# A change to a kernel

A Trainium2 kernel in raw Bass. Each change is traced through the code before it is run; then its result is given, and at the end why.

## The inputs

From the reference program:

~~~python
D_MODEL = 1024
BATCH = 1
SEQ = 256
DEPTH = 2
DEC_BATCH = 8
DEC_SEQ = 1
PAST_LEN = 2048
PAGE_SIZE = 128
N_EVEN = (DEPTH + 1) // 2
N_ODD = DEPTH // 2
GLA_HEADS = 4
GLA_DV = D_MODEL // 2 // GLA_HEADS
GLA_DK = GLA_DV // 2
GLA_KW = GLA_HEADS * GLA_DK
GLA_VW = GLA_HEADS * GLA_DV
GLA_GATE_RANK = 16
GLA_TAU = 16.0
GLA_CHUNK = 16
CONV_CH = D_MODEL // 2
CONV_WIDTH = 31
IN0_SIZES = (GLA_KW, GLA_KW, GLA_VW, GLA_VW, GLA_GATE_RANK, 2 * CONV_CH)
IN0_WIDTH = sum(IN0_SIZES)
MIX0_WIDTH = GLA_VW + CONV_CH
POOL_WINDOWS = (2, 4, 8, 16)
POOL_GROUPS = len(POOL_WINDOWS)
POOL_GC = D_MODEL // POOL_GROUPS
POOL_BUF = max(POOL_WINDOWS) - 1
MOE_GROUPS = 4
MOE_EXPERTS = 4
MOE_TOPK = 2
MOE_FF = 512
ALPHA = (2 * DEPTH) ** 0.25
BETA = (8 * DEPTH) ** -0.25
LN_EPS = 1e-5
kernel_name = "hybrid_gla_conformer_pool_hmoe_step"
~~~

The reference program's inputs, by name, type and shape:

~~~text
x_prompt: float32 [1, 256, 1024]
x_sample: float32 [8, 1, 1024]
state_gla: float32 [1, 8, 4, 64, 128]
state_conv: float32 [1, 8, 30, 512]
state_pool: float32 [1, 8, 15, 1024]
c_prompt: float32 [1, 1024]
c_sample: float32 [8, 1024]
w_ada: float32 [2, 2, 1024, 3072]
b_ada: float32 [2, 2, 3072]
ln_g: float32 [2, 2, 1024]
ln_b: float32 [2, 2, 1024]
w_in_even: float32 [1, 1024, 2576]
w_a2: float32 [1, 16, 256]
b_a: float32 [1, 256]
gla_norm_g: float32 [1, 512]
conv_w: float32 [1, 31, 512]
conv_b: float32 [1, 512]
conv_ln_g: float32 [1, 512]
conv_ln_b: float32 [1, 512]
w_out_even: float32 [1, 1024, 1024]
w_grp_pool: float32 [1, 4, 256, 256]
pool_scale: float32 [1, 1024]
w_out_odd: float32 [1, 1024, 1024]
w_coarse: float32 [2, 1024, 4]
b_coarse: float32 [2, 4]
w_fine: float32 [2, 4, 1024, 4]
b_fine: float32 [2, 4, 4]
w_gate: float32 [2, 4, 4, 1024, 512]
w_up: float32 [2, 4, 4, 1024, 512]
w_down: float32 [2, 4, 4, 512, 1024]
~~~

## The kernel

This version passes the check below. Parts that the changes do not touch are left out, as marked.

~~~python
from contextlib import ExitStack
import numpy as np
import concourse.bass as bass
from concourse import mybir
F32 = mybir.dt.float32
I32 = mybir.dt.int32
BF16 = mybir.dt.bfloat16
ALU = mybir.AluOpType
ACT = mybir.ActivationFunctionType
AX_X = mybir.AxisListType.X
P = 128
D = 1024
KD = D // P
SEQ = 256
NS = 8
T = SEQ + NS
TT = 3
# ... lines 18 to 38 left out
V_LNG, V_LNB, V_BA, V_GN, V_CB, V_CLG, V_CLB, V_PS, V_CW = 96, 128, 160, 162, 166, 170, 174, 178, 186
V_ALL = V_CW + TAPS * CC
K_ID, K_ONE, K_TRI = 0, 128, 256
# ... lines 42 to 125 left out
    def sync(self, back=0):
        if len(self.done) > back:
            self.eng.wait_ge(*self.done[-1 - back])
def build(nc, I, O):
    with ExitStack() as ctx:
# ... lines 131 to 139 left out
        vec = sb("vec", [P, V_ALL])
        x = sb("x", [P, KD, T])
        t1 = sb("t1", [P, KD, T])
        htm = sb("htm", [P, TT, D])
        stat = sb("stat", [P, T])
# ... lines 145 to 149 left out
        lgt = con[0:20, K_MASK + D:K_MASK + D + TT * P]
# ... lines 151 to 155 left out
        acc, t2, h = (big[:, a:a + KD * T].rearrange("p (k t) -> p k t", k=KD)
# ... lines 157 to 175 left out
        hf, t1f, t2f, af = (b[:, :, :].rearrange("p k t -> p (k t)") for b in (h, t1, t2, acc))
        dE = t1f[:, 0:4 * SEQ]
        qt = af[:, 0:4 * SEQ].rearrange("p (a t) -> p a t", a=2)
# ... lines 179 to 181 left out
        vtm = af[:, 0:2 * FF].rearrange("p (a n) -> p a n", a=2)
        vstm = af[:, 2 * FF:3 * FF]
        cs = af[:, 0:2 * D].rearrange("p (a n) -> p a n", a=2)
        conv_prod = part(2 * FF).rearrange("p (a n) -> p a n", a=2)
        wrep = part(FF)
        alr = stat[:, :]
# ... lines 188 to 190 left out
        tapped = [la2[:, 0, 0:SEQ], la2[:, 1, 0:SEQ], part(SEQ), af[:, 1536:1536 + SEQ], af[:, 1536 + SEQ:1536 + 2 * SEQ]]
# ... lines 192 to 204 left out
        pbuf = con[:, K_MASK:K_MASK + D]
# ... lines 206 to 214 left out
        both = part(2 * TT * C).rearrange("p (i t c) -> p i t c", i=2, t=TT)
# ... lines 216 to 242 left out
        outb = htm
# ... lines 244 to 246 left out
        epsb = sb("epsb", [P, 1])
        rowsA = t2f[:, 0:3 * P].rearrange("p (a n) -> p a n", a=3)
        ident = con[:, K_ID:K_ID + P]
        ones = con[:, K_ONE:K_ONE + P]
        tri = con[:, K_TRI:K_TRI + P]
        tokens = con[:, K_TOKENS:K_TOKENS + SEQ + 4 * NS]
        banks = ctx.enter_context(nc.psum_tensor("bank", [P, 8, 512], F32))
        bank = [banks[:, i, :] for i in range(8)]
# ... lines 255 to 274 left out
        GROUP_TILES = [2 * g + c for g in GROUPS for c in range(2)]
        s_con, s_rows, s_x, s_c, s_small, s_state = map(sem, (
            "constants_in", "vectors_in", "x_in", "c_in", "small_in", "state_in"))
        s_mix1 = sem("mixer1_small_in")
        s_con2 = sem("masks_in")
        s_conv = sem("conv_small_in")
        s_final = sem("final_rows_in_out")
# ... lines 282 to 292 stand in the diff
        s_out = sem("stored")
        act_n, dve_n, pool_n = sem("act_steps"), sem("dve_steps"), sem("pool_steps")
        ev = {}
        def E(name):
            if name not in ev:
                ev[name] = sem(name)
            return ev[name]
# ... lines 300 to 324 left out
        def bcast(ap, shape):
            return ap.broadcast_to(shape)
# ... lines 327 to 345 left out
        LN_BASE = [0, KD, 2 * KD + 1, 3 * KD + 1]
        VEC_ROWS = []
        for col, t, r0, name in ((0, 0, 0, "b_ada"), (V_LNG, 1, 0, "ln_g"), (V_LNB, 1, 32, "ln_b"),
# ... lines 349 to 355 left out
        def ln_gain(idx, k):
            return vec[:, V_LNG + KD * idx + k:V_LNG + KD * idx + k + 1]
        def ln_bias(idx, k):
            return vec[:, V_LNB + KD * idx + k:V_LNB + KD * idx + k + 1]
# ... lines 360 to 372 left out
        def tap(j, c):
            return vec[:, V_CW + j * CC + c:V_CW + j * CC + c + 1]
# ... lines 375 to 379 left out
        def _(sp):
# ... lines 381 to 397 left out
            def fill_half(l, e, half):
                ks = slice(KD // 2 * half, KD // 2 * (half + 1))
# ... lines 400 to 443 left out
            sp.wait_ge(E("tm_tr"), 2 * TT)
# ... lines 445 to 483 left out
            sp.wait_ge(E("tm_tr"), 4 * TT)
            fill_expert(1, 0, 2)
            unit_free(sp, (1, 2, 2))
            fill_expert(1, 2, 2)
            unit_free(sp, (1, 3, 0))
            fill_expert(1, 3, 0)
            fill_rest(1)
            for i, n in enumerate(("ln_g", "ln_b")):
# ... lines 492 to 502 stand in the diff
            pending = []
            def keep_warm(n, b):
                for _ in range(n):
                    mm(bank[b][:, 0:2 * P], ident, con[:, 0:2 * P], start=True, stop=True)
            def ada_unit(i, columns=True):
                if i == 0:
# ... lines 509 to 513 left out
                for k in range(KD):
                    for hf in range(2):
                        r = 64 * (k % 2) + 32 * hf
                        last = mm(ada_rows_bank(i)[r:r + 32, 0:2 * P], cT[:, 9 * k:9 * k + 32], w[:, k, 2 * P * hf:2 * P * (hf + 1)],
# ... lines 518 to 522 left out
            def ada_columns():
# ... lines 524 to 531 left out
                for b in range(2):
                    o = ada_bank(i)[:, 36 * n:36 * (n + 1)].rearrange("p (h b w) -> p b h w", h=2, b=2)[:, b]
                    last = mm(o, ada_rows[:, i % 2, P * b:P * (b + 1)], fold, start=True, stop=True)
                last.then_inc(E("ada_tr"), 1)
            def column_sums(name, src, dst):
                n = len(src)
                for i in range(n):
                    last = mm(dst, ones, src[i], start=(i == 0), stop=(i == n - 1))
                last.then_inc(E(name), 1)
            def partial_sums(dst, src, tiles, first):
                for q, m in enumerate(tiles):
                    last = mm(dst[C * q:C * (q + 1), :], ones[:, 0:C], src[:, m, :], start=first is not False, stop=not first,
                              tile_position=(0, C * q))
                return last
            def spread_sum(n, dst, name):
                pe.wait_ge(E("ln_part_copied"), n)
                mm(dst, ones, ln_part[:, :], start=True, stop=True).then_inc(E(name), 1)
            def layer_norm_sum(idx, half):
                pe.wait_ge(E("ln_r"), LN_BASE[idx] + 4 * half + 4)
# ... lines 551 to 553 left out
            def layer_norm_sum_x(idx):
                keep_warm(3, 7)
                for half in range(2):
                    pe.wait_ge(E("ln_r"), LN_BASE[idx] + 4 * half + 5)
                    last = partial_sums(MEAN_PART[idx], x, range(4 * half, 4 * half + 4), not half)
                last.then_inc(E("ln_part_done"), 1)
            def layer_norm_mean(idx):
                spread_sum(2 * idx + 1, LN_SUM[idx], "ln_sum")
            def layer_norm_var(idx):
                for half in range(2):
                    pe.wait_ge(E("ln_sq"), 4 * idx + 2 * half + 2)
                    last = partial_sums(VAR_PART[idx], t2, range(4 * half, 4 * half + 4), not half)
                last.then_inc(E("ln_part_done"), 1)
            def layer_norm_spread(idx):
                spread_sum(2 * idx + 2, LN_VAR[idx], "ln_var")
            def token_major(use, src):
                for t in range(TT):
                    n = min(P, T - t * P)
                    for hf in range(2):
                        b = bank[2 * t + hf]
                        for m in range(4):
                            last = tr(b[0:n, P * m:P * (m + 1)], src[:, 4 * hf + m, t * P:t * P + n], ident)
                        last.then_inc(E("tm_tr"), 1)
            def token_major_out():
                def turn_x(t, k):
                    n = min(P, T - t * P)
                    return tr(XT[t][:, k // 4, P * (k % 4):P * (k % 4 + 1)], x[:, k, t * P:t * P + n], ident)
                for hf in range(2):
                    for k in range(4 * hf, 4 * hf + 4):
                        pe.wait_ge(E("ln_r"), LN_BASE[3] + k + 1 + hf)
                        last = turn_x(0, k)
                        if k == 4 * hf + 3:
                            last.then_inc(E("tm_tr"), 1)
# ... lines 587 to 596 stand in the diff
                        pe.wait_ge(E("h_samples"), 2 * l + 1)
                        for i in range(KD):
                            last = mm(LOGITS_S[l], wr[:, l, i, :], h[:, i, SEQ:T], start=(i == 0), stop=(i == KD - 1))
                        last.then_inc(E("route_logits"), 1)
                    h_ready(pe, 2 * l, k)
                    last = mm(LOGITS[l][:, 0:SEQ], wr[:, l, k, :], h[:, k, 0:SEQ], start=(k == 0), stop=(k == KD - 1))
                last.then_inc(E("route_logits"), 1)
                pe.wait_ge(E("route_lg"), 2 * l + 2)
                for t in range(TT):
                    last = tr(ROUTE[:, 20 * t:20 * t + 20], lgt[:, P * t:P * (t + 1)], ident[0:20, 0:20])
                last.then_inc(E("route_logits"), 1)
            def ranks(l):
# ... lines 609 to 611 left out
                mm(RANKS, tri, flat, start=True, stop=False)
                mm(RANKS[:, 2 * EXPERTS:3 * EXPERTS], ident, con[:, K_NONE:K_NONE + EXPERTS], start=False, stop=False)
                mm(RANKS[:, 3 * EXPERTS:], ones[0:NS, :], flat[0:NS, 2 * EXPERTS:3 * EXPERTS], start=False, stop=False)
                mm(RANKS[:, EXPERTS:3 * EXPERTS], ones, flat[:, 0:2 * EXPERTS], start=False, stop=False)
                for t in range(2, TT + 1):
                    last = mm(RANKS[:, EXPERTS * t:], ones, flat[:, 0:EXPERTS * (TT + 1 - t)], start=False, stop=(t == TT))
                last.then_inc(E("route_ranks"), 1)
            def moe(l):
                m = M[l]
                def gather(n):
                    pe.wait_ge(m["picked"], n)
                    for t in range(TT):
                        for q in range(4):
                            last = mm(GATH[C * q:C * (q + 1), :].rearrange("p (k i) -> p k i", k=KD), pk[:, t, :],
# ... lines 626 to 628 left out
                def tables():
                    pe.wait_ge(m["hots_ready"], l + 1)
                    for n in range(2 * TT):
                        i, t = divmod(n, TT)
                        for q in range(4):
                            last = mm(TABS[C * q:C * (q + 1), 0:2 * NCH], hot_r[:, i, t, :],
# ... lines 635 to 637 left out
                def gate_up(wgu, ks):
                    for k in ks:
                        for q in range(4):
                            cols = wgu[:, :, FF * k:FF * (k + 1)].rearrange("p a (j q i) -> p q a j i", j=KF, q=4)[:, q]
                            last = mm(GU[C * q:C * (q + 1), :].rearrange("p (a j i) -> p a j i", a=2, j=KF),
# ... lines 643 to 645 left out
                def down(wd):
                    for q in range(4):
                        for dq in range(4):
                            last = mm(Y[C * dq:C * (dq + 1), :], hidt[:, C * q:C * (q + 1)],
# ... lines 650 to 652 left out
                def clear_sums(*which):
                    nothing, finite = ysb.bitcast(BF16), con[:, 0:2 * P].bitcast(BF16)
                    for b in which:
                        n = 2 * NS * 4 if b == 6 else 2 * SEQ
                        mm(bank[b][:, 0:n], nothing[:, 0:P], finite[:, 0:n], start=True, stop=False)
# ... lines 658 to 660 left out
                def sample_sums(final=False):
                    for q in range(4):
                        last = mm(SAMPLES[C * q:C * (q + 1), :], sct[:, SEQ:], ysb[:, DK * q:DK * (q + 1)], start=False, stop=final,
                                  tile_position=(0, C * q))
                    return last
                def scatter(final=False):
                    for b in range(2):
                        for dq in range(4):
                            r = slice(C * dq, C * (dq + 1))
                            last = mm(SUM[2 * dq + b], ysb[r, P * b:P * (b + 1)], sct[r, 0:SEQ], start=False, stop=final and b == 1,
# ... lines 671 to 718 left out
                tr(SAMPLES_T, smp, ident).then_inc(m["samples_turned"], 1)
            pe.wait_ge(s_con, 16)
            pe.wait_ge(E("silu_c"), 1)
            for k in range(KD):
                last = tr(bank[5][:, 9 * k:9 * k + 9], cs[0:9, 0, P * k:P * (k + 1)], ident[0:9, 0:9])
# ... lines 724 to 726 left out
            for i, n in enumerate((96, 90, 124)):
                o = (0, 96, 186)[i]
                last = tr(bank[4][:, o:o + n], rowsA[0:n, i, :], ident[0:n, 0:n])
            last.then_inc(E("opening_tr"), 1)
            pe.wait_ge(s_x, 32)
            for k in range(KD):
                if k >= 4:
                    pe.wait_ge(E("x_copied"), k - 3)
                for t in range(TT):
                    n = min(P, T - t * P)
                    last = tr(bank[k % 4][:, t * P:t * P + n], htm[0:n, t, P * k:P * (k + 1)], ident[0:n, 0:n])
# ... lines 738 to 858 left out
            mm(bank[5][:, 0:HEADS * NS], ones, t1[:, 0:4, SEQ:T], start=True, stop=True).then_inc(E("norm_sums"), 1)
# ... lines 860 to 863 left out
            mm(bank[3][:, 0:T], ones, ln_part[:, :], start=True, stop=True).then_inc(E("norm_sums"), 1)
            pe.wait_ge(E("norm_sq"), 1)
            partial_sums(bank[0][:, 0:T], t2, range(HEADS), None).then_inc(E("norm_sums"), 1)
            pe.wait_ge(E("norm_sq"), 3)
            partial_sums(bank[4][:, 0:T], t2[:, CC:], range(CC), None).then_inc(E("norm_sums"), 1)
            ada_columns()
            pe.wait_ge(E("cn_part_copied"), 2)
            mm(bank[4][:, 0:T], ones, ln_part[:, :], start=True, stop=True).then_inc(E("norm_sums"), 1)
# ... lines 872 to 940 left out
            for i, m in enumerate(GROUP_TILES):
                g, hf = m // 2, m % 2
# ... lines 943 to 974 left out
        def _(act):
            fn = nc.scalar.activation
            A = Steps(act, act_n)
# ... lines 978 to 1029 left out
            def taps(n0, n1):
                for n in range(n0, n1):
                    c, j = SHARED[n]
                    if n == 2 * TAPS:
                        A(fn(extra, glu[:, c, j:j + SEQ], ACT.Identity, scale=tap(j, c)), E("tapped"))
                        continue
                    if j == 0:
                        act.wait_ge(E("z_copied_d"), 3 + c)
                        A(fn(t1[:, 4 + c, 0:SEQ], glu[:, c, 0:SEQ], ACT.Identity, scale=tap(0, c),
                             bias=vec[:, V_CB + c:V_CB + c + 1]), E("tapped"))
# ... lines 1040 to 1042 left out
                    A(fn(tapped[n % TAPPED], glu[:, c, j:j + SEQ], ACT.Identity, scale=tap(j, c)), E("tapped"))
# ... lines 1044 to 1061 left out
            A(fn(dE[:, 0:2 * SEQ], dE[:, 0:2 * SEQ], ACT.Exp), E("kl_exp"))
# ... lines 1063 to 1080 left out
            def warm_up(func):
                i = next(warmed)
                A(fn(warm[:, i:i + 1], epsb[:, :], func))
            warm_up(ACT.Sqrt)
# ... lines 1085 to 1087 left out
            A(fn(t2[:, 0:4, :], t1[:, 0:4, :], ACT.Square), E("norm_sq"))
            for p in range(2):
                act.wait_ge(E("norm_c"), p + 2)
                c = slice(4 + 2 * p, 6 + 2 * p)
                A(fn(t2[:, c, :], t1[:, c, :], ACT.Square), E("norm_sq"))
            act.wait_ge(E("norm_sums"), 4)
            A(fn(rstd4, bank[0][:, 0:T], ACT.Sqrt, scale=1.0 / DV, bias=epsb[:, 0:1]), E("norm_std"))
# ... lines 1095 to 1097 left out
            A(fn(stat[:, :], bank[4][:, 0:T], ACT.Sqrt, scale=1.0 / (C * FF), bias=epsb[:, 0:1]), E("norm_std"))
            warm_up(ACT.Silu)
            for c in range(CC):
                act.wait_ge(E("cn_hat"), c // 2 + 1)
                A(fn(acc[:, 4 + c, :], t1[:, 4 + c, :], ACT.Silu, scale=vec[:, V_CLG + c:V_CLG + c + 1],
                     bias=vec[:, V_CLB + c:V_CLB + c + 1]), E("cn_silu"))
            for i in range(6, 9):
                ada_unit(i)
            def layer_norm(idx, units=()):
# ... lines 1107 to 1109 left out
                for p in range(4):
                    act.wait_ge(E("ln_c"), 4 * idx + p + 1)
                    A(fn(t2[:, 2 * p:2 * p + 2, :], t1[:, 2 * p:2 * p + 2, :], ACT.Square), E("ln_sq"))
# ... lines 1113 to 1116 left out
                act.wait_ge(E("ln_var"), idx + 1)
                A(fn(stat[:, :], LN_VAR[idx], ACT.Sqrt, scale=1.0 / (C * D), bias=epsb[:, 0:1]), E("ln_std"))
# ... lines 1119 to 1121 left out
                for m in range(ACT_TILES):
                    act.wait_ge(E("ln_n"), 4 * idx + m // 2 + 1)
                    A(fn(h[:, m, 0:SEQ], t1[:, m, 0:SEQ], ACT.Identity, scale=ada[:, s, KD + m, 0:1],
                         bias=ada[:, s, m, 0:1]), E("ln_h"))
                if idx == 1:
                    act.wait_ge(E("ln_n"), 4 * idx + 4)
                    ada_unit(16)
                    for i, m in enumerate(GROUP_TILES):
                        A(fn(x[:, m, :], t1[:, m, :], ACT.Identity, scale=ln_scaled[:, 0, KD + m:KD + m + 1],
                             bias=ln_scaled[:, 1, KD + m:KD + m + 1]), E("x_copied"))
                        if i == 3:
                            ada_unit(17)
            def token_major(use, dst, t):
                n = min(P, T - t * P)
                for hf in range(2):
                    act.wait_ge(E("tm_tr"), 6 * use + 2 * t + hf + 1)
                    copy(dst[0:n, t, :].rearrange("p (k m i) -> p m k i", k=KD, m=KD)[:, 4 * hf:4 * (hf + 1)],
                         bank[2 * t + hf][0:n, :].rearrange("p (m i k) -> p m k i", m=4, k=KD), E("tm_a"))
            def routing_logits(l):
                act.wait_ge(E("logits_zeroed"), l + 1)
                act.wait_ge(E("route_logits"), 3 * l + 2)
                A(fn(lgt[:, 0:SEQ], LOGITS[l], ACT.Identity, bias=br[:, l:l + 1]), E("route_lg"))
            def routing_exp(l, i):
                act.wait_ge(E("route_d"), 2 * l + i)
                A(fn(small[5 * i - 4], small[5 * i - 5], ACT.Exp), E("route_e"))
            def moe(l):
# ... lines 1148 to 1150 left out
                with act.Fori(0, total) as g:
                    g1 = act.snap(g + 1)
                    act.wait_ge(m["gu_done"], g1)
                    fn(silu, GU[:, 0:P], ACT.Silu).then_inc(m["silu_done"], 1)
                    act.wait_ge(m["down_done"], g1)
                    act.wait_ge(m["scattered"], g1)
                    fn(ysb, Y, ACT.Copy).then_inc(m["y_copied"], 1)
# ... lines 1158 to 1168 left out
            warm_up(ACT.Sqrt)
# ... lines 1170 to 1173 left out
            warm_up(ACT.Sqrt)
# ... lines 1175 to 1178 left out
            for i, m in enumerate(GROUP_TILES):
                act.wait_ge(E("grp_done"), i + 1)
                A(fn(t2[:, m, :], bank[4 + i % 4][:, 0:T], ACT.Identity, scale=vec[:, V_PS + m:V_PS + m + 1]),
                  E("grp_copied"))
            ada_unit(18)
            ada_unit(19)
            warm_up(ACT.Sqrt)
            layer_norm(2, (20, 21))
# ... lines 1187 to 1197 stand in the diff
            S = Steps(dve, dve_n)
            def tt(out, a, b, op, signal=None):
                return S(v.tensor_tensor(out, a, b, op), signal)
            def ts(out, a, s1, s2, op0, op1, signal=None):
                return S(v.tensor_scalar(out, a, s1, s2, op0, op1), signal)
            def stt(out, a, s, b, op0, op1, signal=None):
                return S(v.scalar_tensor_tensor(out=out, in0=a, scalar=s, in1=b, op0=op0, op1=op1), signal)
# ... lines 1205 to 1208 left out
            S(v.memset(epsb[:, :], EPS))
# ... lines 1210 to 1217 left out
            both = ident.rearrange("p (k h w) -> p k h w", k=2, h=2)[:, :, :, 0:9]
# ... lines 1219 to 1221 left out
            S(v.tensor_copy(vec[:, :], bank[4][:, 0:V_ALL]))
            S.sync()
            for i, c0 in enumerate((V_LNG, V_LNB)):
                one_op(ln_scaled[:, i, :], vec[:, c0:c0 + 3 * KD], ALPHA, ALU.mult)
            def ada_copy(s, first):
# ... lines 1227 to 1231 left out
                tt(ada[:, s, n0:n1, :], src[:, 9 * n0:9 * n1].rearrange("p (n w) -> p n w", w=9),
                   vec[:, 24 * s + n0:24 * s + n1].unsqueeze(2).broadcast_to([P, n1 - n0, 9]), ALU.add, E("ada_copied"))
# ... lines 1234 to 1238 left out
            def fold_norm(s):
                g, b = (ln_scaled[:, i, KD * (s - 1):KD * s].unsqueeze(2).broadcast_to([P, KD, 9]) for i in range(2))
                shift, scale, spare = (ada[:, s, KD * i:KD * (i + 1), :] for i in range(3))
                S.sync()
                tt(spare, scale, b, ALU.mult)
                tt(scale, scale, g, ALU.mult)
# ... lines 1245 to 1254 left out
            def projected(name, s, b0):
                S.sync()
                for m in range(KD):
                    dve.wait_ge(E(name + "_done"), m + 1)
                    src = bank[b0 + m % 4][:, 0:T]
                    tt(stat[:, NS * m:NS * (m + 1)], src[:, SEQ:T], ada[:, s, 2 * KD + m, 1:9], ALU.mult)
                    stt(t1[:, m, 0:SEQ], src[:, 0:SEQ], ada[:, s, 2 * KD + m, 0:1], x[:, m, 0:SEQ], ALU.mult, ALU.add,
                        E(name + "_taken"))
                    S.sync(1)
                    tt(t1[:, m, SEQ:T], stat[:, NS * m:NS * (m + 1)], x[:, m, SEQ:T], ALU.add, E("ln_r"))
# ... lines 1265 to 1270 left out
            def layer_norm(idx):
                dve.wait_ge(E("ln_sum"), idx + 1)
                for p in range(4):
                    stt(t1[:, 2 * p:2 * p + 2, :], LN_SUM[idx].unsqueeze(1).broadcast_to([P, 2, T]), -1.0 / (C * D),
                        (t1, x)[idx % 2][:, 2 * p:2 * p + 2, :], ALU.mult, ALU.add, E("ln_c"))
# ... lines 1276 to 1280 left out
                dve.wait_ge(E("ln_std"), idx + 1)
                S(v.reciprocal(stat[:, :], stat[:, :]))
                S.sync()
                for p in range(4):
                    if idx == 2 and p == 2:
                        modulation()
                    tt(t1[:, 2 * p:2 * p + 2, :], t1[:, 2 * p:2 * p + 2, :],
                       stat[:, :].unsqueeze(1).broadcast_to([P, 2, T]), ALU.mult, E("ln_n"))
# ... lines 1289 to 1304 left out
            for n in range(2):
                dve.wait_ge(E("z_done"), 3 + n)
                one_op(la[:, n, :], bank[Z_BANK[2 + n]][:, 0:T], vec[:, V_BA + n:V_BA + n + 1], ALU.add, E("z_copied_d"))
# ... lines 1308 to 1312 left out
            stt(la, la, 0.0, la2, ALU.min, ALU.subtract)
# ... lines 1314 to 1316 left out
            for a in range(2):
                S(v.tensor_tensor_scan(bcum[:, SEQ * a:SEQ * (a + 1)], con[:, K_ONE:K_ONE + 1].broadcast_to([P, SEQ]),
                                       la[:, a, 0:SEQ], 0.0, ALU.mult, ALU.add))
            dve.wait_ge(E("z_copied_a"), 5)
            S(v.memset(epsb[:, :], EPS), E("level_qk"))
# ... lines 1322 to 1326 left out
            def level_diff(s):
# ... lines 1328 to 1332 left out
                ref = bb[:, :, 0, b2 - 1:b2].broadcast_to([P, m, b2])
                tt(dd[:, :, 1, :], bb[:, :, 1, :], ref, ALU.subtract)
                tt(dd[:, :, 0, :], ref, bb[:, :, 0, :], ALU.subtract, E("level_diff"))
            def level_qk(s):
# ... lines 1337 to 1340 left out
                c = slice(SEQ * (s % 2), SEQ * (s % 2 + 1))
                tt(qt[:, :, c], q_[:, :, 0:SEQ], ex, ALU.mult)
                tt(kt[:, :, c], k_[:, :, 0:SEQ], ex, ALU.mult, E("level_qk"))
            def level_copy(s):
                dve.wait_ge(E("level_done"), s + 1)
                S.sync()
                for r in range(2):
# ... lines 1348 to 1354 left out
                    mk = con[:, m0:m0 + P].unsqueeze(1).unsqueeze(1).broadcast_to([P, 2, 2, P])
# ... lines 1356 to 1365 left out
            def taps(i0, i1):
                for c, j in tap_order[i0:i1]:
                    if j == 0:
                        ts(t1[:, 4 + c, 0:SEQ], glu[:, c, 0:SEQ], tap(0, c), vec[:, V_CB + c:V_CB + c + 1],
                           ALU.mult, ALU.add)
                    else:
                        dve.wait_ge(*newest[c])
                        stt(t1[:, 4 + c, 0:SEQ], glu[:, c, j:j + SEQ], tap(j, c), t1[:, 4 + c, 0:SEQ], ALU.mult, ALU.add,
# ... lines 1374 to 1377 left out
            for s in range(1, LEVELS + 2):
# ... lines 1379 to 1384 left out
                if s == 3:
                    dve.wait_ge(s_state, 32)
                    dve.wait_ge(E("decay_act"), 2)
                    for a in range(2):
                        tt(st4[:, :, a, :], st4[:, :, a, :], asmp[:, a, :].unsqueeze(2).broadcast_to([P, NS, DV]), ALU.mult)
# ... lines 1390 to 1394 left out
            tt(dE[:, 0:2 * SEQ].rearrange("p (a t) -> p a t", a=2), b3[:, :, SEQ - 1:SEQ].broadcast_to([P, 2, SEQ]),
               b3, ALU.subtract, E("kl_diff"))
            def state_update(i):
                dve.wait_ge(E("vb_done"), i + 1)
                b = bank[2 + i % 2]
                for a in range(2):
                    pv = b.rearrange("p (b a n) -> p b a n", b=2, a=2)[:, :, a, :]
                    tt(pv, pv, k_[:, a, SEQ + 2 * i:SEQ + 2 * i + 2].unsqueeze(2).broadcast_to([P, 2, DV]), ALU.mult)
# ... lines 1403 to 1405 left out
            lastw = vec[:, V_CW + HIST * CC:V_CW + HIST * CC + CC].unsqueeze(2).broadcast_to([P, CC, NS])
            tt(ysmp, glu[:, :, HIST + SEQ:HIST + T], lastw, ALU.mult)
            S.sync()
            tt(ysmp, ysmp, vec[:, V_CB:V_CB + CC].unsqueeze(2).broadcast_to([P, CC, NS]), ALU.add)
# ... lines 1410 to 1427 left out
            for i in range(2):
                stt(t1[:, 2 * i:2 * i + 2, 0:SEQ], bank[(1, 7)[i]][:, :].rearrange("p (a t) -> p a t", a=2), -1.0 / DV,
                    t1[:, 2 * i:2 * i + 2, 0:SEQ], ALU.mult, ALU.add)
            stt(t1[:, 0:4, SEQ:T], bank[5][:, 0:HEADS * NS].rearrange("p (a t) -> p a t", a=4), -1.0 / DV,
                t1[:, 0:4, SEQ:T], ALU.mult, ALU.add, E("norm_c"))
            dve.wait_ge(E("norm_sums"), 3)
            for p in range(2):
                c = slice(4 + 2 * p, 6 + 2 * p)
                stt(t1[:, c, :], bank[3][:, 0:T].unsqueeze(1).broadcast_to([P, 2, T]), -1.0 / (C * FF), t1[:, c, :],
# ... lines 1437 to 1439 left out
            tt(acc[:, 0:4, :], t1[:, 0:4, :], g_, ALU.mult)
            dve.wait_ge(E("norm_std"), 1)
            S(v.reciprocal(rstd4, rstd4), E("on_rec"))
            dve.wait_ge(E("norm_std"), 2)
            S(v.reciprocal(stat[:, :], stat[:, :]))
            S.sync()
            for p in range(2):
                c = slice(4 + 2 * p, 6 + 2 * p)
                tt(t1[:, c, :], t1[:, c, :], stat[:, :].unsqueeze(1).broadcast_to([P, 2, T]), ALU.mult, E("cn_hat"))
            dve.wait_ge(E("on_spread"), 1)
            for hd in range(HEADS):
                stt(acc[:, hd, :], bank[(5, 1, 2, 3)[hd]][:, 0:T], 1.0 / C, acc[:, hd, :], ALU.mult, ALU.mult, E("out0_src"))
            ada_copy(0, 4)
            projected("out0", 0, 0)
            dve.wait_ge(E("mix0_stored"), 1)
            clear_chunk(0)
# ... lines 1456 to 1489 stand in the diff
                if least is None:
                    tt(eq, src, op, ALU.is_equal)
                    S.sync()
                    tt(eq, eq, desc, ALU.mult)
                else:
                    stt(eq, src, least, desc, op, ALU.mult)
                S.sync()
                S(v.tensor_reduce(top, eq, AX_X, ALU.max))
                S.sync()
                tt(out, eq, top.broadcast_to([P, TT, 4]), ALU.is_equal)
            def routing(l):
                wide = lambda ap: ap.broadcast_to([P, TT, 4])
# ... lines 1502 to 1511 left out
                tt(d1, lg[:, :, 0:4], wide(mx), ALU.subtract, E("route_d"))
# ... lines 1513 to 1516 left out
                wide_grp = grp.unsqueeze(3).broadcast_to([P, TT, 4, 4])
# ... lines 1518 to 1523 left out
                tt(d2, fs, wide(m1), ALU.subtract, E("route_d"))
                first_of(b1, eq, top, d2, 0.0, ALU.is_ge)
                S.sync()
                stt(f2, b1, -FAR, d2, ALU.mult, ALU.add)
# ... lines 1528 to 1533 left out
                tt(mask.rearrange("p t (e g) -> p t g e", g=4), wide_grp, num.unsqueeze(2).broadcast_to([P, TT, 4, 4]),
                   ALU.mult, E("route_mask"))
                for i, b in enumerate((b1, b2)):
                    tt(pick[i].rearrange("p t (e g) -> p t g e", g=4), wide_grp,
                       b.unsqueeze(2).broadcast_to([P, TT, 4, 4]), ALU.mult)
# ... lines 1539 to 1547 left out
                wide4 = lambda ap, n: ap.unsqueeze(1).unsqueeze(1).broadcast_to([P, 2, TT, n])
                tt(over, count.unsqueeze(2).broadcast_to([P, EXPERTS, STEPS]),
                   con[:, K_NCH:K_NCH + STEPS].unsqueeze(1).broadcast_to([P, EXPERTS, STEPS]), ALU.is_gt)
# ... lines 1551 to 1555 left out
                tt(cbase, incl, nch, ALU.subtract)
                S.sync()
                stt(rank2, cbase.unsqueeze(1).broadcast_to([P, TT, EXPERTS]), float(C), ranks, ALU.mult, ALU.add)
                S.sync()
                tt(prods, pick2, rank2.unsqueeze(1).broadcast_to([P, 2, TT, EXPERTS]), ALU.mult)
# ... lines 1561 to 1563 left out
                tt(past, pslot.unsqueeze(3).broadcast_to([P, 2, TT, NCH + 1]),
# ... lines 1565 to 1567 left out
                tt(hot_b, past[:, :, :, 0:NCH], past[:, :, :, 1:NCH + 1], ALU.subtract)
                S.sync(1)
                stt(pslot, psum_c, -float(C), pslot, ALU.mult, ALU.add)
                S.sync()
                tt(hot_r, wide4(con[:, K_SLOT:K_SLOT + C], C), pslot.unsqueeze(3).broadcast_to([P, 2, TT, C]),
# ... lines 1573 to 1577 left out
                S(v.reciprocal(den, den))
# ... lines 1579 to 1588 left out
                tt(hot_c[:, :, :, 0, :], hot_b,
                   con[:, K_TOK:K_TOK + TT].unsqueeze(1).unsqueeze(3).broadcast_to([P, 2, TT, NCH]), ALU.mult)
                tt(hot_c[:, :, :, 1, :], hot_b, wsel.rearrange("p (i t) -> p i t", i=2).unsqueeze(3).broadcast_to(
                    [P, 2, TT, NCH]), ALU.mult, M[l]["hots_ready"])
                ada_copy(*((2, 0), (3, 4))[l])
            def moe(l):
# ... lines 1595 to 1617 left out
                raw = stat[:, 0:NS * KD].rearrange("p (k b) -> p k b", k=KD)
                S(v.tensor_copy(smp.rearrange("p (i n) -> p i n", i=2), SAMPLES.unsqueeze(1).broadcast_to([P, 2, DK])),
                  m["samples_copied"])
                for i in range(KD):
                    if i == 4:
                        dve.wait_ge(m["samples_turned"], l + 1)
                        for hf in range(2):
                            r = slice(DK * hf, DK * (hf + 1))
                            view = lambda ap: ap.rearrange("p (q r) b -> p r q b", r=2)
                            tt(view(raw[r]), SAMPLES_T[r].rearrange("p (r h q b) -> p h r q b", r=2, h=2, q=4)[:, hf],
# ... lines 1628 to 1633 stand in the diff
            S(v.memset(pb[:, :, 0:16], 0.0))
            S(v.memset(pa[:, :, 0:16], 0.0))
            layer_norm(1)
            dve.wait_ge(E("pool_hist_done"), 1)
            dve.wait_ge(E("h_samples"), 2)
            tt(psmp, h[:, :, SEQ:T], POOLED.rearrange("p (k b) -> p k b", k=KD), ALU.add)
            for n, g in enumerate(GROUPS):
                c, w = slice(2 * g, 2 * g + 2), WINDOWS[g]
# ... lines 1642 to 1650 left out
                rc = con[:, K_RCNT + RAMP * g:K_RCNT + RAMP * (g + 1)].unsqueeze(1).broadcast_to([P, 2, RAMP])
                tt(src[:, c, 16:16 + RAMP], src[:, c, 16:16 + RAMP], rc, ALU.mult)
                dve.wait_ge(E("x_copied"), KD + 2 * n + 2)
                S.sync()
                stt(t1[:, c, 0:SEQ], src[:, c, 16:PW], 1.0 / w, h[:, c, 0:SEQ], ALU.mult, ALU.subtract)
                stt(t1[:, c, SEQ:T], psmp[:, c, :], 1.0 / w, h[:, c, SEQ:T], ALU.mult, ALU.subtract, E("pooled"))
            ada_copy(2, 4)
            projected("out1", 2, 4)
# ... lines 1659 to 1665 stand in the diff
        def _(pool):
            v = nc.gpsimd
            B = Steps(pool, pool_n)
            def store(dst, src):
                stores[0] += 1
                pool.dma_start(dst, src).then_inc(s_out, 16)
            stores = [0]
# ... lines 1673 to 1703 left out
            store(O[6][0, :, 0:HIST - 1, :], I["state_conv"][0, :, 1:HIST, :])
            store(O[7][0, :, 0:PBUF - 1, :], I["state_pool"][0, :, 1:PBUF, :])
            pool.wait_ge(E("gfin_copied"), 1)
            for a in range(2):
                store(O[2][0, 0, 2 * a:2 * a + 2].rearrange("h k v -> (h k) v"), gfin[:, a, :])
            pool.wait_ge(E("state_new"), 1)
            for a in range(2):
                store(O[5][0, :, 2 * a:2 * a + 2].rearrange("b h k v -> (h k) b v"), st4[:, :, a, :])
            pool.wait_ge(E("conv_rows_copied"), 1)
            store(O[3][0, 0], conv_rows[0:HIST, :])
            store(O[6][0, :, HIST - 1, :], conv_rows[HIST:HIST + NS, :])
# ... lines 1715 to 1717 left out
            def moe(l):
# ... lines 1719 to 1722 left out
                def picks(g, g1):
                    v.tensor_tensor(flat, all_r, all_b[:, :, bass.ds(g, 1)].broadcast_to([P, 2 * TT, C]), ALU.mult)\
# ... lines 1725 to 1751 left out
            pool.wait_ge(E("ln_r"), LN_BASE[1] + 1)
            pool.dma_start(wgrp, I["w_grp_pool"][0].rearrange("g (c p) n -> p g c n", p=P)).then_inc(s_conv, 16)
            pool.wait_ge(E("prow_copied"), 2)
            store(O[4][0, 0], prow[0:PBUF, :])
            store(O[7][0, :, PBUF - 1, :], prow[PBUF:PBUF + NS, :])
# ... lines 1757 to 1760 left out
            pool.wait_ge(s_final, 16 * 6)
# ... lines 1762 to 1765 left out
_OUTS = [(1, SEQ, D), (NS, 1, D), (1, 1, HEADS, DK, DV), (1, 1, HIST, FF), (1, 1, PBUF, D),
         (1, NS, HEADS, DK, DV), (1, NS, HIST, FF), (1, NS, PBUF, D)]
# ... lines 1768 to 1781 left out
~~~

## The check

Each version is built for the chip and then run in the instruction-level simulator with its race detector on. The run must end, and the outputs must be finite and agree with the reference within bounds. A version can fail by a data race, a semaphore race, a deadlock, NaN or inf, wrong values, a read of memory that it has not written, or a refusal by the build. The simulator fills memory that was never written with NaN and refuses most reads of bytes that still belong to an earlier tile.

## Change 1, to the kernel above

~~~diff
--- before.py
+++ after.py
@@ -282,11 +282,16 @@
         final_rows = ring[:, 4, 0:2 * D].rearrange("p (i n) -> p i n", i=2)
         FINAL_AFFINE = {n: I[n].rearrange("l s d -> (l s) d")[3:4, :] for n in ("ln_g", "ln_b")}
         XT = [banks[:, 0:2, :], banks[:, 2:4, :], banks[0:NS, 6:8, :]]
-        moments = stat[:, 64:100].rearrange("p (t h n) -> p t h n", t=TT, h=2)
-        mean_var = stat[:, 104:104 + 2 * TT].rearrange("p (t n) -> p t n", n=2)
-        final_rstd, final_shift = stat[:, 112:112 + TT], stat[:, 116:116 + TT]
+        moments = stat[:, 64:76].rearrange("p (h n) -> p h n", h=2)
+        mean_var = stat[:, 104:106]
+        final_rstd = stat[:, 112:114]
+        half_sum, half_mean, minus_mean, square_sum = stat[:, 116:118], stat[:, 118:119], stat[:, 120:121], stat[:, 122:123]
+        sample_rstd = stat[:, 128:128 + NS]
+        SAMPLE_SUM, SAMPLE_VAR = bank[7][:, 2 * P:2 * P + NS], bank[7][:, 3 * P:3 * P + NS]
+        sample_c = acc[:, :, SEQ:T]
+        sample_sq = t2[:, :, SEQ:T]
         final_z = t1f[:, 0:2 * D].rearrange("p (t n) -> p t n", t=2)
-        final_s = af[0:NS, 0:D]
+        final_w = t2[:, 0:4, 0:SEQ].rearrange("p (h a) t -> p h a t", h=2)
         unit_in = {i: sem(f"slot_filled{i}") for i in range(NSLOT) if not RING <= i < NSLOT - 1}
         first_in, down_in = ([sem(f"{n}_in{j}") for j in range(4)] for n in ("first_matrix", "down"))
         second_in, second_in2 = ([sem(f"{n}_in{j}") for j in range(3)] for n in ("second_matrix", "second_matrix_rest"))
@@ -492,11 +497,11 @@
                 sp.dma_start(final_rows[:, i, :], FINAL_AFFINE[n].broadcast_to([P, D])).then_inc(s_final, 16)
             sp.wait_ge(E("final_done"), 1)
             sp.dma_start(O[0][0, 0:P, :], outb[:, 0, :]).then_inc(s_final, 16)
+            sp.wait_ge(E("final_std"), 4)
+            sp.dma_start(O[1][:, 0, :], outb[0:NS, 2, :]).then_inc(s_final, 16)
             for hf in range(2):
                 sp.wait_ge(E("final_done"), hf + 2)
                 sp.dma_start(O[0][0, P:SEQ, 512 * hf:512 * (hf + 1)], outb[:, 1, 512 * hf:512 * (hf + 1)]).then_inc(s_final, 16)
-            sp.wait_ge(E("final_done"), 4)
-            sp.dma_start(O[1][:, 0, :], outb[0:NS, 2, :]).then_inc(s_final, 16)
         @block.tensor
         def _(pe):
             mm, tr = nc.tensor.matmul, nc.tensor.transpose
@@ -587,10 +592,19 @@
                         for j in ([], [0, 1])[k] if k < 2 else [k]:
                             last = turn_x(1, j)
                     last.then_inc(E("tm_tr"), 1)
-                    pe.wait_ge(E("ln_r"), LN_BASE[3] + 5 + 4 * hf)
-                    for k in range(4 * hf, 4 * hf + 4):
-                        last = turn_x(2, k)
-                    last.then_inc(E("tm_tr"), 1)
+                    if hf == 0:
+                        pe.wait_ge(E("ln_r"), LN_BASE[3] + 5)
+                        for k in range(KD):
+                            last = mm(SAMPLE_SUM, ones, x[:, k, SEQ:T], start=(k == 0), stop=(k == KD - 1))
+                        last.then_inc(E("ln_sum"), 1)
+                pe.wait_ge(E("ln_sq"), 4 * 3 + 1)
+                for k in range(KD):
+                    last = mm(SAMPLE_VAR, ones, sample_sq[:, k, :], start=(k == 0), stop=(k == KD - 1))
+                last.then_inc(E("ln_var"), 1)
+                pe.wait_ge(E("ln_n"), 4 * 3 + 1)
+                for k in range(KD):
+                    last = tr(XT[2][:, k // 4, P * (k % 4):P * (k % 4 + 1)], sample_c[:, k, :], ident)
+                last.then_inc(E("tm_tr"), 1)
             def routing(l):
                 for k in range(KD):
                     if k == ACT_TILES:
@@ -1187,11 +1201,27 @@
             route(1, (22, 23))
             moe(1)
             warm_up(ACT.Sqrt)
+            def half_of_second(hf):
+                act.wait_ge(E("tm_tr"), 4 * TT + 2 * hf + 2)
+                A(fn(final_w[:, hf],
+                     XT[1][:, hf, :].rearrange("p (a t) -> p a t", a=2), ACT.Copy, accum_out=half_sum[:, hf:hf + 1]))
+                A.sync()
+            half_of_second(0)
+            A(fn(half_mean, half_sum[:, 0:1], ACT.Copy, scale=-1.0 / D))
+            act.wait_ge(E("ln_c"), 4 * 3 + 1)
+            A(fn(sample_sq, sample_c, ACT.Square), E("ln_sq"))
+            half_of_second(1)
+            A(fn(minus_mean, half_sum[:, 1:2], ACT.Identity, scale=-1.0 / D, bias=half_mean), E("final_std"))
+            act.wait_ge(E("ln_var"), 4)
+            A(fn(sample_rstd, SAMPLE_VAR, ACT.Sqrt, scale=1.0 / D, bias=epsb[:, 0:1]), E("ln_std"))
             act.wait_ge(E("final_moments"), 1)
-            A(fn(final_rstd, mean_var[:, :, 1], ACT.Sqrt, bias=epsb[:, 0:1]), E("final_std"))
-            act.wait_ge(E("final_moments"), 2)
-            A(fn(final_s.rearrange("p (a n) -> p a n", a=2), XT[2], ACT.Identity, scale=final_rstd[0:NS, 2:3],
-                 bias=final_shift[0:NS, 2:3]), E("final_std"))
+            A(fn(final_rstd[:, 0:1], mean_var[:, 1:2], ACT.Sqrt, bias=epsb[:, 0:1]), E("final_std"))
+            act.wait_ge(E("final_std"), 2)
+            A(fn(final_w, XT[1].rearrange("p h (a t) -> p h a t", a=2), ACT.Square, bias=minus_mean, accum_out=square_sum))
+            A.sync()
+            A(fn(final_rstd[:, 1:2], square_sum, ACT.Sqrt, scale=1.0 / D, bias=epsb[:, 0:1]), E("final_std"))
+            act.wait_ge(E("tm_tr"), 4 * TT + 5)
+            A(fn(outb[0:NS, 2, :].rearrange("p (a n) -> p a n", a=2), XT[2], ACT.Copy), E("final_std"))
         @block.vector
         def _(dve):
             v = nc.vector
@@ -1456,34 +1486,37 @@
             layer_norm(0)
             def final_norm():
                 for hf in range(2):
-                    for t in range(TT):
-                        n = min(P, T - t * P)
-                        dve.wait_ge(E("tm_tr"), 4 * TT + TT * hf + t + 1)
-                        S(v.bn_stats(moments[0:n, t, hf, :], XT[t][:, hf, :]))
-                S.sync()
-                for t in range(TT):
-                    n = min(P, T - t * P)
-                    S(v.bn_aggr(mean_var[0:n, t, :], moments[0:n, t, :, :]), E("final_moments") if t == TT - 1 else None)
-                S.sync()
+                    dve.wait_ge(E("tm_tr"), 4 * TT + 2 * hf + 1)
+                    S(v.bn_stats(moments[:, hf, :], XT[0][:, hf, :]))
+                S.sync()
+                S(v.bn_aggr(mean_var, moments), E("final_moments"))
                 gain, bias = (final_rows[:, i, :] for i in range(2))
+                halves = lambda ap: ap.rearrange("p (a n) -> p a n", a=2)
                 dve.wait_ge(s_final, 32)
-                for t in range(2):
-                    stt(final_z[:, t, :].rearrange("p (a n) -> p a n", a=2), XT[t], mean_var[:, t, 0:1],
-                        gain.rearrange("p (a n) -> p a n", a=2), ALU.subtract, ALU.mult)
-                    if t == 0:
-                        dve.wait_ge(E("final_std"), 1)
-                        S(v.reciprocal(final_rstd, final_rstd))
-                        S.sync()
-                        stt(final_shift, mean_var[:, :, 0], -1.0, final_rstd, ALU.mult, ALU.mult, E("final_moments"))
-                        stt(outb[:, 0, :], final_z[:, 0, :], final_rstd[:, 0:1], bias, ALU.mult, ALU.add, E("final_done"))
+                dve.wait_ge(E("final_moments"), 1)
+                stt(halves(final_z[:, 0, :]), XT[0], mean_var[:, 0:1], halves(gain), ALU.subtract, ALU.mult)
+                dve.wait_ge(E("ln_std"), 4)
+                S(v.reciprocal(sample_rstd, sample_rstd))
+                S.sync()
+                tt(sample_c, sample_c, sample_rstd.unsqueeze(1).broadcast_to([P, KD, NS]), ALU.mult)
+                dve.wait_ge(E("final_std"), 2)
+                S(v.reciprocal(final_rstd[:, 0:1], final_rstd[:, 0:1]))
+                S.sync(1)
+                affine = [vec[:, c + KD * 3:c + KD * 4].unsqueeze(2).broadcast_to([P, KD, NS]) for c in (V_LNG, V_LNB)]
+                tt(sample_c, sample_c, affine[0], ALU.mult)
+                S.sync()
+                tt(sample_c, sample_c, affine[1], ALU.add, E("ln_n"))
+                stt(outb[:, 0, :], final_z[:, 0, :], final_rstd[:, 0:1], bias, ALU.mult, ALU.add, E("final_done"))
+                for hf in range(2):
+                    c = slice(512 * hf, 512 * (hf + 1))
+                    stt(final_z[:, 1, c], XT[1][:, hf, :], minus_mean, gain[:, c], ALU.add, ALU.mult)
+                    if hf == 0:
+                        dve.wait_ge(E("final_std"), 3)
+                        S(v.reciprocal(final_rstd[:, 1:2], final_rstd[:, 1:2]))
                 S.sync()
                 for hf in range(2):
                     c = slice(512 * hf, 512 * (hf + 1))
                     stt(outb[:, 1, c], final_z[:, 1, c], final_rstd[:, 1:2], bias[:, c], ALU.mult, ALU.add, E("final_done"))
-                dve.wait_ge(E("final_std"), 2)
-                tt(final_s, final_s, gain[0:NS], ALU.mult)
-                S.sync()
-                tt(outb[0:NS, 2, :], final_s, bias[0:NS], ALU.add, E("final_done"))
             def first_of(out, eq, top, src, least, op):
                 S.sync()
                 desc = con[:, K_DESC:K_DESC + 4].unsqueeze(1).broadcast_to([P, TT, 4])
@@ -1628,6 +1661,10 @@
                                view(gate[r, :, 1:9]), ALU.mult)
                         S.sync()
                         tt(x[:, :, SEQ:T], x[:, :, SEQ:T], raw, ALU.add, E("ln_r"))
+                    if l and i == KD - 2:
+                        dve.wait_ge(E("ln_sum"), 4)
+                        stt(sample_c, SAMPLE_SUM.unsqueeze(1).broadcast_to([P, KD, NS]), -1.0 / D, x[:, :, SEQ:T],
+                            ALU.mult, ALU.add, E("ln_c"))
                     stt(x[:, i, 0:SEQ], SUM[i], gate[:, i, 0:1], x[:, i, 0:SEQ], ALU.mult, ALU.add, E("ln_r"))
             routing(0)
             moe(0)
@@ -1659,7 +1696,6 @@
             clear_chunk(1)
             layer_norm(2)
             routing(1)
-            S(v.memset(stat[:, 64:128], 1.0))
             moe(1)
             final_norm()
         @block.gpsimd
~~~

### Trace

1. The diff, hunk by hunk.
 - Names: `moments` is now stat 64:76, `mean_var` 104:106, `final_rstd` 112:114, sums and means 116:123, `sample_rstd` 128:136. `SAMPLE_SUM`/`SAMPLE_VAR` are bank 7 columns 256:264 and 384:392. `sample_c` is in acc, `sample_sq` and `final_w` are in t2.
 - sync: the sample store now waits `final_std` 4 and sits before the `final_done` 2 and 3 stores.
 - tensor: the two per-half sample transposes become SAMPLE_SUM, SAMPLE_VAR and one late set of eight.
 - scalar: sums and squares of tile 1, square and sqrt for samples, last copy.
 - vector: bn_stats on tile 0 only, sample norm channel-major, tile 1 by `minus_mean`.
 - merge: a centring `stt` at i = 6 for l = 1. The `stat[:, 64:128]` memset is removed.

2. `tm_tr` counts. Before the end it stands at 4*3 = 12. Half 0 gives 13 (tile 0) and 14 (tile 1), half 1 gives 15 and 16, samples 17. The vector waits are 12+2hf+1 = 13, 15; the scalar waits are 14, 16 and 17. All match.

3. Reused counters. Three norms leave `ln_sum` 3, `ln_c` 12, `ln_sq` 12, `ln_var` 3, `ln_std` 3, `ln_n` 12. The new waits are 4, 13, 13, 4, 4, 13, each with one new increment. `final_std` goes 1 (minus_mean), 2 (rstd 0), 3 (rstd 1), 4 (sample copy), all from the scalar queue. `final_moments` goes to 1, `final_done` to 3. `s_final` receives 2 loads + 1 + 1 + 2 = 6 DMAs, equal to `16 * 6`. The vector wait for 32 comes before `final_done` 1 and before `ln_n`, so no store can help to meet it.

4. Can the merge block? LN_BASE[3] = 25. i = 0..3 give 26..29, the sample add at i = 4 gives 30, i = 4, 5 give 31 and 32. At i = 6 the vector engine waits `ln_sum` 4. The tensor engine needs 29 for k = 3, then 30 for the sum: both have already been given. It does not block. The centring reads `x[:, :, SEQ:T]`, written by the vector engine itself; a same-engine read needs a wait, and `ln_sum` 4 follows the tensor engine's `ln_r` 30 wait, which closes it.

5. Other cycles. After half 1 (needs `ln_r` 34) the tensor engine waits `ln_sq` 13, given by the scalar engine after `ln_c` 13. The scalar engine then waits `tm_tr` 16, `ln_var` 4, `final_moments` 1; the last needs only `tm_tr` 15. The vector engine waits `ln_std` 4, then `final_std` 2, then gives `ln_n` 13, then waits `final_std` 3. The scalar wait for `tm_tr` 17 comes after increment 3. sync waits `final_std` 4 before `final_done` 2, and only gpsimd's last wait needs sync's stores. No cycle.

6. Bank 7. Old code wrote it only after `ln_r` 34; now it is written after 30. Could it hold a SUM still to be read? `keep_warm(3, 7)` overwrites columns 0:256 of bank 7 after moe(0) with no wait in that function, and the tile 1 turns filling bank 2 by `ln_r` 29 with the paired j = 0, 1 fit SUM pairs from bank 2 on. SUM's definition is left out. SAMPLES_T is read before `ln_r` 30. SAMPLE_VAR is written after `ln_sq` 13, hence after the vector read of SAMPLE_SUM. The transposes overwrite columns of both sums after `ln_n` 13, which follows `ln_std` 4, the scalar read. Ordered throughout.

7. Accumulation flags: SAMPLE_SUM is closed by `stop` before SAMPLE_VAR starts in the same bank, so clearing the bank's bits harms no open group.

8. Scalar engine same-queue reads. `half_mean` reads `half_sum` after `A.sync()`. `minus_mean` reads both after the second `A.sync()`, which waits an unsignalled step later than `half_mean`. Square reads `minus_mean` after `final_std` 2, and the last Sqrt follows an `A.sync()`. `final_w` is rewritten after those waits too. `final_w` takes columns 0:256, `sample_sq` 256:264: disjoint.

9. Vector same-queue reads. `S.sync(1)` after the `final_rstd[:, 0:1]` reciprocal reaches the preceding `sample_c` multiply, which the next multiply needs. The following `S.sync()` also covers that reciprocal, so `outb[:, 0]` is safe. The last `S.sync()` covers both `final_z` halves and the second reciprocal. `bn_aggr` follows `S.sync()`, and `mean_var` is read after `final_moments` 1. Rewriting `sample_c` follows `ln_std` 4, hence the scalar Square and its matmuls.

10. Values. `ones` over 128 partitions and eight tiles gives the full sum, so 1/D is right (1/(C*D) belonged to replicated partial sums). `minus_mean` = -(s0+s1)/D; Square with that bias gives the centred squares; 1/D and eps agree. Vector then computes (x - mean)*gain*rstd + bias. The affine columns 96+24:96+32 and 128+24:128+32 are norm 3, as is row 3 of `FINAL_AFFINE`. Channel k*128+p lands in XT[2] at k//4, 128*(k%4): right.

11. Removed memset: it covered partitions 8..127 of tile 2's `mean_var`. No new read touches an unwritten partition: moments, sums and rstd are written on all 128. `sample_rstd` is written before its reciprocal. That `accum_out` overwrites rather than adds is not stated in the Trainium skill; this is a residual risk.

12. Bank sharing between vector and scalar. Square reads banks 2 and 3 after `final_std` 2; vector's `stt(final_z[:, 1, c], XT[1][:, hf, :]...` also reads bank 2, held only by that same `final_std` 2. Nothing orders the pair. The Trainium skill's PSUM page says that on silicon reads against reads collide also. Does it fall in the simulator? It is two reads with no data hazard. After count 2, the vector engine first does a reciprocal, two small multiplies and a 1024-wide `stt` (above 1 µs), while the scalar Square of 1024 columns takes about 280 + 853 ns. Overlap is marginal. Bank 3 is read still later. A strict bank detector could name this.

13. Overlays: whether acc and t2 sample columns carry moe data near the merge's end is in left-out lines. SUM being ready means that gathers and scatters were consumed, and `layer_norm(1)` overwrites t2 after the same merge.

14. Operand legality: shapes [P,2,2,256], [P,2,512] and [8,2,512] match on both sides, each vector `stt` has one PSUM input, and gpsimd touches none.

15. Weighing: counts, waits and arithmetic all close. The riskiest access is the unordered read pair on banks 2 and 3, both being reads and separated by the long `outb[:, 0]` step. Next come hidden overlays of acc and t2. The forecast is a pass, with a bank conflict as the main alternative.

Verdict before the run: it passes the check (chance of passing: 74 in 100).

### Result

The version failed with a data race.

~~~text
PsumBankConflict: PSUM bank conflict (core 0): DVE READ(bank) and the earlier Activation READ(bank) both use PSUM bank 2, partitions 0-31, and nothing orders them: the earlier instruction is Activation instruction #352 and engine DVE is only synchronized with Activation instructions through #351.
Prior Instruction I-6118 : ACT Activation wait:S[final_std]>=2 out=[dt.float32@arena_set+40064:[[44288, 128], [264, 4], [1, 256]], dt.float32@stat_set+122:[[264, 128], [1, 1]]] in=[dt.float32@bank_set+1024:[[4096, 128], [1, 1024]], dt.float32@stat_set+120:[[264, 128], [1, 1]], 1, 0] func=ActivationFunctionType.Square  update:S[act_steps]++1
Current Instruction I-7061 : DVE TensorScalarPtr out=[dt.float32@t1_set+1024:[[2112, 128], [1, 512]]] in=[dt.float32@bank_set+1024:[[4096, 128], [1, 512]], dt.float32@stat_set+120:[[264, 128], [1, 1]], dt.float32@arena_set+20480:[[44288, 128], [1, 512]]] op0=AluOpType.add reverse0=False op1=AluOpType.mult reverse1=False apply_transpose=False is_tensor_scalar_addr=False is_scalar_tensor_tensor=True is_tensor_tensor_scan=False negate_second_output=False  update:S[dve_steps]++1
~~~

## Trying a fix

Step 12 found this: Activation #352 is the Square over `XT[1]`, the DVE instruction is `stt(final_z[:, 1, c], XT[1][:, hf, :]...` at hf = 0. DVE is synchronized only through #351. Both reads need ordering; `final_std` 3 follows Square's `A.sync()`, so waiting there first suffices.

~~~diff
--- before.py
+++ after.py
@@ -1508,9 +1508,9 @@
                 tt(sample_c, sample_c, affine[1], ALU.add, E("ln_n"))
                 stt(outb[:, 0, :], final_z[:, 0, :], final_rstd[:, 0:1], bias, ALU.mult, ALU.add, E("final_done"))
+                dve.wait_ge(E("final_std"), 3)
                 for hf in range(2):
                     c = slice(512 * hf, 512 * (hf + 1))
                     stt(final_z[:, 1, c], XT[1][:, hf, :], minus_mean, gain[:, c], ALU.add, ALU.mult)
                     if hf == 0:
-                        dve.wait_ge(E("final_std"), 3)
                         S(v.reciprocal(final_rstd[:, 1:2], final_rstd[:, 1:2]))
                 S.sync()
~~~

The moved wait puts both vector reads, banks 2 and 3, behind the Square. No count changes. The scalar engine reaches `final_std` 3 without any later vector step, since `final_moments` 1 is already given, so no cycle appears. The second reciprocal stays behind the wait. The remaining risk is a fault the stopped run had not reached, in the last sample copy or the stores; it weighs little. Chance of passing: 88 in 100.

The patched version passed the check.

The pass confirms that the missing order was the fault. The patch cures it: the `hf` = 0 read now follows the `Square`, while the `hf` = 1 read already did, so the sentence "Both reads need ordering" is wrong about the second. It gives up the overlap of that first read with the `Square` and the second `Sqrt`. No other printed place shows the same slip, and the patched version was not run on a chip.

## Why change 1 failed

The rule, from the message, is that two engines using one bank on the same partitions (it names 0-31) must be ordered, even when both only read. The original kernel's closing norm read `XT[1]` only on the vector engine; the scalar engine took `XT[2]`.

On a chip (not run), the Trainium skill's PSUM page says that overlapping reads of one bank and quadrant raise `PSUM_COLLISION` and mostly return wrong data. Harm therefore depends on the two reads overlapping in time.

The trace in hindsight. Step 12 found the pair, then asked whether two reads without a data hazard matter, and set against that an estimate of durations. Step 15 turned this into "separated by the long `outb[:, 0]` step" and forecast a pass.

Two things were assumed: that read against read may be harmless to the checker, and that elapsed time can stand in for an order. The second fails whatever the durations are, and step 12 had already cited the PSUM page on read-read collisions. Its own figures, over 1 µs against about 1133 ns, gave no margin.

Step 15 is also wrong to call the reads on banks 2 and 3 both unordered: the bank 3 read was already ordered by the wait for `final_std` 3. The hidden overlays of `acc` and `t2`, named second, stand unchanged in the patched version, which passed. Two slips are harmless: of the "two small multiplies" in step 12 the second is an add, and step 14's "one PSUM input" should read at most one, since the `stt` steps that write `outb` have none.

To carry over. When a change gives a second engine an access to a PSUM bank in the same 32-partition quadrant, find a wait that puts one engine's access after the other's completion, even if both only read; an estimate of how long the instructions between them take is not an order.
